# A change to a kernel

A Trainium2 kernel in Tile. Each change is traced through the code before it is run; then its result is given, and at the end why.

## The inputs

From the reference program:

~~~python
D_MODEL = 1024
BATCH = 1
SEQ = 512
DEPTH = 2
GLA_HEADS = 4
GLA_DK = 64
GLA_DV = 128
GLA_RANK = 16
GLA_TAU = 16.0
GLA_CHUNK = 64
DIFF_HEADS = 4
DIFF_DH = 64
DIFF_DV = 2 * DIFF_DH
Q_BLOCK = 128
REL_BUCKETS = 32
REL_MAX_DIST = 128
N_GROUPS = 4
EXPERTS_PER_GROUP = 8
N_EXPERTS = N_GROUPS * EXPERTS_PER_GROUP
TOP_K = 2
D_EXPERT = D_MODEL // 2
RMS_EPS = 1e-6
GLA_QK_W = GLA_HEADS * GLA_DK
GLA_V_W = GLA_HEADS * GLA_DV
DIFF_QK_W = DIFF_HEADS * 2 * DIFF_DH
DIFF_V_W = DIFF_HEADS * DIFF_DV
IN_SPLITS = (GLA_QK_W, GLA_QK_W, GLA_V_W, GLA_V_W, GLA_RANK, GLA_RANK,
             DIFF_QK_W, DIFF_QK_W, DIFF_V_W, D_MODEL, D_MODEL)
D_IN = GLA_QK_W * 2 + GLA_V_W * 2 + GLA_RANK * 2 + DIFF_QK_W * 2 + DIFF_V_W + D_MODEL * 2
kernel_name = 'hybrid_gla_diffattn_hmoe_encoder'
_drawn_inputs = setup_inputs
def setup_inputs(seed: int = 0) -> dict:
    key = jax.random.key(seed)
    ks = jax.random.split(key, 26)
    nrm = lambda k, shape, s: jax.random.normal(k, shape, jnp.float32) * s
    gain = lambda k, shape: 1.0 + 0.05 * jax.random.normal(k, shape, jnp.float32)
    D = D_MODEL
    return {
        'x': nrm(ks[0], (BATCH, SEQ, D), 1.0),
        'c': nrm(ks[1], (BATCH, D), 1.0),
        'w_ada': nrm(ks[2], (DEPTH, D, 6 * D), 0.5 * D ** -0.5),
        'b_ada': nrm(ks[3], (DEPTH, 6 * D), 0.01),
        'norm1_g': gain(ks[4], (DEPTH, D)),
        'norm2_g': gain(ks[5], (DEPTH, D)),
        'w_in': nrm(ks[6], (DEPTH, D, D_IN), D ** -0.5),
        'gla_w_up': nrm(ks[7], (DEPTH, 2, GLA_RANK, GLA_QK_W), GLA_RANK ** -0.5),
        'gla_b_up': nrm(ks[8], (DEPTH, 2, GLA_QK_W), 0.1),
        'gla_norm_g': gain(ks[9], (DEPTH, GLA_DV)),
        'diff_qnorm_g': gain(ks[10], (DEPTH, DIFF_DH)),
        'diff_knorm_g': gain(ks[11], (DEPTH, DIFF_DH)),
        'diff_lambda': nrm(ks[12], (DEPTH, 4, DIFF_DH), 0.1),
        'diff_subnorm_g': gain(ks[13], (DEPTH, DIFF_DV)),
        'rel_bias': nrm(ks[14], (REL_BUCKETS, DIFF_HEADS), 0.5),
        'w_branch_a': nrm(ks[15], (DEPTH, GLA_V_W, D), GLA_V_W ** -0.5),
        'w_branch_b': nrm(ks[16], (DEPTH, DIFF_V_W, D), DIFF_V_W ** -0.5),
        'w_out': nrm(ks[17], (DEPTH, D, D), D ** -0.5),
        'w_router_group': nrm(ks[18], (DEPTH, D, N_GROUPS), D ** -0.5),
        'b_router_group': nrm(ks[19], (DEPTH, N_GROUPS), 0.01),
        'w_router_expert': nrm(ks[20], (DEPTH, D, N_EXPERTS), D ** -0.5),
        'b_router_expert': nrm(ks[21], (DEPTH, N_EXPERTS), 0.01),
        'w_expert_in': nrm(ks[22], (DEPTH, N_EXPERTS, D, 2 * D_EXPERT), D ** -0.5),
        'w_expert_out': nrm(ks[23], (DEPTH, N_EXPERTS, D_EXPERT, D), D_EXPERT ** -0.5),
    }
def setup_inputs(seed=0):
    import zlib
    import numpy as np
    out = dict(_drawn_inputs(seed))
    spreads = {}
    factors = {'b_ada': 3.212,
     'gla_b_up': 5.709,
     'gla_norm_g': 4.387,
     'diff_qnorm_g': 8.0,
     'diff_knorm_g': 8.0,
     'diff_lambda': 5.984,
     'diff_subnorm_g': 4.096,
     'rel_bias': 2.711,
     'b_router_group': 8.0,
     'b_router_expert': 6.913}
    for name, (base, spread) in spreads.items():
        noise = np.random.default_rng([zlib.crc32(name.encode()), seed]).standard_normal(out[name].shape)
        drawn = base * np.exp(spread * noise) if base else spread * noise
        out[name] = __import__('jax').numpy.asarray(drawn.astype(out[name].dtype))
    for name, factor in factors.items():
        out[name] = (out[name] * factor).astype(out[name].dtype)
    return out
~~~

## The kernel

This version passes the check below. Parts that the changes do not touch are left out, as marked.

~~~python
import math
from contextlib import ExitStack
import concourse.bass as bass
import concourse.tile as tile
from concourse import mybir
from concourse.bass import ds
F32 = mybir.dt.float32
F32R = mybir.dt.float32r
BF16 = mybir.dt.bfloat16
I32 = mybir.dt.int32
U8 = mybir.dt.uint8
AF = mybir.ActivationFunctionType
ALU = mybir.AluOpType
AX = mybir.AxisListType
PSUM = bass.MemoryType.PSUM
DRAM = bass.MemoryType.DRAM
P = 128
D = 1024
S = 512
NT = S // P
KT = D // P
H = 4
NE = 32
CAP = 64
NSP = 16
NFIX = 4
NWIDE = 2
NPL = NE + NWIDE
# ... lines 29 to 34 left out
def build(tc, x_in, c_in, w_ada, b_ada, norm1_g, norm2_g, w_in, gla_w_up, gla_b_up, gla_norm_g,
          diff_qnorm_g, diff_knorm_g, diff_lambda, diff_subnorm_g, rel_bias,
          w_branch_a, w_branch_b, w_out, w_rg, b_rg, w_re, b_re, w1, w2, out, depth=2, dbg=None):
    nc = tc.nc
    top = ExitStack()
    def pool(name, side=None, space=None, bufs=1):
# ... lines 41 to 43 left out
        if space is not None:
# ... lines 45 to 48 left out
    wp = top.enter_context(pool("wp"))
    ps_m = top.enter_context(pool("ps_m", space=PSUM))
    ps_s = top.enter_context(pool("ps_s", space=PSUM))
    dr = top.enter_context(pool("dr", space=DRAM))
# ... lines 53 to 55 left out
    def s_bank(name):
        return ps_s.tile([P, 512], F32, tag="s", name=name, bufs=4)
    def const(shape, dt, name):
        return cp.tile(shape, dt, name=name, tag=name)
    ident = const([P, P], F32, "ident")
    nc.gpsimd.memset(ident, 0.0)
    nc.gpsimd.affine_select(ident, ident, pattern=[[-1, P]], compare_op=ALU.not_equal, fill=1.0,
# ... lines 63 to 74 left out
    for k, (step, chan, op) in enumerate([(1, -1, ALU.is_ge), (-1, 1, ALU.is_ge),
                                          (-1, 1, ALU.is_gt), (1, -1, ALU.is_gt)]):
        nc.gpsimd.affine_select(tri[:, k, :], tri[:, k, :], pattern=[[step, P]], compare_op=op, fill=0.0,
# ... lines 78 to 89 left out
    before = const([P, P], BF16, "before")
# ... lines 91 to 93 left out
    nc.gpsimd.affine_select(before, before, pattern=[[1, P]], compare_op=ALU.is_gt, fill=0.0,
                            base=0, channel_multiplier=-1)
    ip_cm = pool("ip")
    ip = ip_cm.__enter__()
    def iota(shape, name, pattern, base=0, chan=0):
        ti = ip.tile([P, 512], I32, tag="iota_i", name=f"{name}_i", bufs=2)
# ... lines 100 to 109 left out
    exp_no = slot_no[:, 0:NE]
    slot_1 = slot_no[:, 1:65]
    caps = iota([8], "caps", [[CAP, 8]], base=CAP)
    unit_no = slot_no[:, 0:NSP]
    pair_no = iota([8], "pair_no", [[2, 8]])
    tie = iota([NE], "tie", [[-1, NE]], base=NE - 1)
    nc.vector.tensor_scalar(tie[:, 0:NFIX], tie[:, 0:NFIX], float(1 << 20), None, op0=ALU.add)
    place = const([P, NPL], F32, "place")
    nc.vector.tensor_copy(place[:, 0:NFIX], exp_no[:, 0:NFIX])
    pv_ = place[:, NFIX:NFIX + 4 * NWIDE].rearrange("p (g c) -> p g c", c=4)
    for c_ in range(2):
# ... lines 121 to 126 stand in the diff
        rb = bp.tile([P, H * 32], F32, tag="acc", name="rb", bufs=2)
        nc.sync.dma_start(rb, rel_bias.rearrange("(o b) h -> o (b h)", o=1).broadcast_to([P, H * 32]))
        rb = rb.rearrange("p (b h) -> p h b", h=H)
        halves = []
        for half in range(2):
            F = wp.tile([P, H, 512], F32, tag="w", name=f"F{half}", bufs=NW)
            o = 512 * half - 511
            for (lo, b), (hi, _) in zip(BUCKETS[:-1], BUCKETS[1:]):
                lo, hi = max(lo, o), min(hi, o + 512)
                if lo < hi:
                    nc.scalar.activation(F[:, :, lo - o:hi - o], rb[:, :, b:b + 1].broadcast_to([P, H, hi - lo]), AF.Copy)
            if half == 1:
                nc.gpsimd.memset(F[:, :, 511:512], 0.0)
            halves.append(F)
        return halves
    def bias_store(halves):
        for half, F in enumerate(halves):
# ... lines 144 to 151 left out
    for l_ in range(2):
        nc.sync.dma_start(rows[24 + 32 * l_:56 + 32 * l_, :], b_ada[l_:l_ + 1, 0:4 * D].rearrange("o (k p) -> (o k) p", p=P))
# ... lines 154 to 157 left out
    p_ = s_bank("vecs_p")
    nc.tensor.transpose(p_[:, 0:88], rows[0:88, :], ident[0:88, 0:88])
    nc.vector.tensor_copy(vecs, p_[:, 0:88])
# ... lines 161 to 163 left out
    ct = pp.tile([P, KT], F32, name="ct")
# ... lines 165 to 168 left out
    gb = pp.tile([P, KT], F32, name="gb")
# ... lines 170 to 175 left out
    def ada_cols(l, j, tp, name):
        t = pp.tile([P, KT], F32, tag=name, name=name, bufs=1)
        v = tp.tile([P, D], F32, tag="bias", name=f"{name}_r", bufs=2)[0:KT, 0:P]
        nc.sync.dma_start(v, rows_d[j].rearrange("o (k p) -> (o k) p", p=P))
        p = s_bank(f"{name}_p")
        nc.tensor.transpose(p[:, 0:KT], v, ident[0:KT, 0:KT])
        nc.vector.tensor_tensor(t, p[:, 0:KT], bcol[:, l, 8 * j:8 * j + 8], op=ALU.add)
        return t
    rows_d = dr.tile([6, 1, D], F32, name="rows_d")
    def ada_ahead(l, j, ap, slot):
        acc = ap.tile([P, D], F32, tag="acc", name=f"acc{l}_{j}", bufs=2)
        for q in range(4):
            w = slot(f"wada{l}_{j}{q}").rearrange("p a n -> p (a n)").rearrange("p (k n) -> p k n", k=2)
# ... lines 189 to 195 left out
        def total():
            p = s_bank(f"acc{l}_{j}_p")
            for n in range(2):
                ns = slice(n * 512, (n + 1) * 512)
                nc.tensor.matmul(p[64 * n:64 * n + 1, :], ones[:, 0:1], acc[:, ns], start=True, stop=True)
            for n in range(2):
                ns, r_ = slice(n * 512, (n + 1) * 512), slice(64 * n, 64 * n + 1)
                nc.scalar.activation(acc[r_, ns], p[r_, :], AF.Copy)
# ... lines 204 to 212 left out
    def rstd_of(ss, n, tp):
# ... lines 214 to 218 left out
        yi = tp.tile([P, w_], I32, tag="rs_y", name="rs_y", bufs=1)
# ... lines 220 to 223 left out
        nc.vector.tensor_scalar(yi, ss.bitcast(I32), 1, None, op0=ALU.logical_shift_right)
# ... lines 225 to 239 left out
    def low_part(lo, src, hi, spare=None):
        flip[0] += 1
        if flip[0] % 4 == 0 if spare is None else spare:
# ... lines 243 to 249 left out
    def project(src, act, name, sp, natural, evac, ready=(), spare=0):
        nk = src.shape[0] // P
        banks = [mm_bank(f"{name}_b{j}") for j in range(4)]
        for q in range(nk // 4):
            w = ready[q] if q < len(ready) else load_w(src[q * 512:(q + 1) * 512].rearrange("(k p) n -> p k n", p=P), f"{name}_w{q}")
            for kk in range(4):
# ... lines 256 to 258 left out
                nc.scalar.activation(whi, w[:, kk, :], AF.Copy)
                low_part(wlo, w[:, kk, :], whi, k < spare if spare else None)
                ahi, alo = act(k)
                for j in range(4):
                    js = slice(j * P, (j + 1) * P)
# ... lines 264 to 269 left out
    xs = dr.tile([NT, P, D], F32, name="xs")
    x_src = x_in.rearrange("o (t p) d -> (o t) p d", p=P)
    shift = {0: pp.tile([P, KT], F32, name="shift0")}
    gain = {0: pp.tile([P, KT], F32, name="gain0")}
    first_ada, first_w = [], []
    ss0 = ap0.tile([P, NT], F32, name="ss0")
    def load_quarter(q):
        w = ap0.tile([P, KT, 2, 256], F32, tag="w0", name=f"wada0_q{q}", bufs=4)
        for a in range(2):
            for i, j in enumerate((1, 0)):
# ... lines 280 to 282 left out
        first_ada.append(w)
# ... lines 284 to 286 left out
    for q in range(4):
        load_quarter(q)
        if q % 2 == 0:
            w = wp.tile([P, 4, 512], F32, tag="w", name=f"qk0_w{q}", bufs=NW)
            first_w.append(w)
# ... lines 292 to 295 left out
    def add_quarter(q):
        acc = ap0.tile([P, 2, 256], F32, tag="acc", name=f"acc0_q{q}", bufs=2)
        for k in range(KT):
# ... lines 299 to 314 left out
    for l in range(depth):
        lam_init = 0.8 - 0.6 * math.exp(-0.3 * l)
        slot_h = lambda dt, nm: pp.tile([P, 512], dt, tag="h", name=nm, bufs=2 * KT)
# ... lines 318 to 329 left out
        with pool(f"n1_{l}") as n1:
            def across(k):
                p = s_bank(f"xT{l}_{k}")
                for t in range(NT):
                    src = xn[t // 2][:, t % 2, :] if l == 0 else x[:, t, :]
                    ins = nc.tensor.transpose(p[:, t * P:(t + 1) * P], src[:, k * P:(k + 1) * P], ident)
# ... lines 336 to 355 left out
                    xg_[k] = n1.tile([P, S], F32, tag="xg", name=f"xg{l}_{k}", bufs=KT)
# ... lines 357 to 367 left out
            def first_qk():
# ... lines 369 to 390 left out
                V, G = nc.vector, nc.gpsimd
# ... lines 392 to 530 left out
            th = g.tile([P, 512], F32, tag="on", name=f"th{l}_{j}", bufs=2)
# ... lines 532 to 542 left out
        def out_norm(po, gain, name, wpool, oT, h, nb):
            sq = wpool.tile([P, NT, P], F32, tag="on", name=f"{name}_sq", bufs=nb)
# ... lines 545 to 549 left out
            on = wpool.tile([P, NT, P], F32, tag="on", name=f"{name}_on", bufs=nb)
# ... lines 551 to 553 left out
            pt = s_bank(f"{name}_T")
# ... lines 555 to 558 left out
        def gla_decays(h):
            n_ = f"g{l}_{h}"
# ... lines 561 to 595 left out
        def gla_chunks(h, qdT, kiT, dec):
            n_ = f"g{l}_{h}"
# ... lines 598 to 626 left out
        def gla_out(h, qdT, aT, st, so):
            n_ = f"g{l}_{h}"
# ... lines 629 to 640 left out
        now = gla_decays(0)
# ... lines 642 to 652 left out
        for h in range(H):
            next_vector()
            got = gla_chunks(h, *now)
            next_vector()
            if h + 1 < H:
                now = gla_decays(h + 1)
# ... lines 659 to 679 left out
        nc.vector.tensor_reduce(le, lp, axis=AX.X, op=ALU.add)
# ... lines 681 to 700 left out
        for h in range(H):
            n_ = f"a{l}_{h}"
# ... lines 703 to 707 left out
            for c_ in range(2):
                cs = slice(h * P + 64 * c_, h * P + 64 * c_ + 64)
                for src, nm in ((dq, "q"), (dk, "k")):
                    pt = s_bank(f"{n_}_t{nm}{c_}")
                    nd = a.tile([P, NT, 2, 64], F32, tag="on", name=f"{n_}_{nm}n{c_}", bufs=5)
                    nc.vector.tensor_tensor(
                        nd, src[:, :, cs].rearrange("p t (o d) -> p t o d", o=1).broadcast_to([P, NT, 2, 64]),
                        ss8[:, 0 if nm == "q" else 1, :, 2 * h + c_].rearrange(
                            "p (t o d) -> p t o d", o=1, d=1).broadcast_to([P, NT, 2, 64]), op=ALU.mult)
                    for t in range(NT):
                        nc.tensor.transpose(pt[:, t * P:(t + 1) * P], nd[:, t].rearrange("p o d -> p (o d)"), ident)
                    hi_ = a.tile([P, S], F32R, tag=nm + "h", name=f"{n_}_{nm}h{c_}", bufs=2)
                    if nm == "q":
                        lo_ = a.tile([P, S], F32R, tag="ql", name=f"{n_}_ql{c_}", bufs=2)
                        nc.scalar.activation(hi_, pt, AF.Copy, scale=gqk)
                        nc.vector.scalar_tensor_tensor(lo_, pt, gqk, hi_.bitcast(F32), op0=ALU.mult, op1=ALU.subtract)
                        qh.append(hi_)
                        ql.append(lo_)
                    else:
                        nc.scalar.activation(hi_, pt, AF.Copy)
                        nc.vector.tensor_tensor(hi_[64:128], pt[64:128], hi_[64:128].bitcast(F32), op=ALU.subtract)
                        kk_.append(hi_)
            po = s_bank(f"{n_}_o")
            for qt in range(NT):
                m_ = f"{n_}_{qt}"
                mx = a.tile([P, 2], F32, tag="mx", name=f"{m_}_mx", bufs=3)
                sm = a.tile([P, 2], F32, tag="sm", name=f"{m_}_sm", bufs=3)
                es = []
                for c_ in range(2):
                    pl = s_bank(f"{m_}_l{c_}")
                    qs = slice(qt * P, (qt + 1) * P)
                    nc.tensor.matmul(pl, qh[c_][:, qs], kk_[c_], start=True, stop=False)
                    nc.tensor.matmul(pl, ql[c_][:, qs], kk_[c_], start=False, stop=True)
                    e = a.tile([P, S], F32, tag="e", name=f"{m_}_e{c_}", bufs=4)
# ... lines 742 to 746 left out
                    es.append(e)
# ... lines 748 to 751 left out
                pw = s_bank(f"{m_}_w")
                for k in range(NT):
                    nc.tensor.transpose(pw[:, k * P:(k + 1) * P], es[0][:, k * P:(k + 1) * P], ident)
                wT = a.tile([P, S], F32, tag="on", name=f"{m_}_wT", bufs=5)
                nc.scalar.activation(wT, pw, AF.Copy)
# ... lines 757 to 759 left out
            for i in range(2):
                obT[i][h] = slot_o(F32R, f"obT{l}_{i}{h}")
            out_norm(po, sbg.rearrange("p (o d) -> p o d", o=1).broadcast_to([P, NT, P]), f"{n_}_n", a, obT, h, 5)
        def gate(c0, dst, slot, name):
            for n in range(2):
# ... lines 765 to 767 left out
                project(w_in[l, :, c0 + 512 * n:c0 + 512 * (n + 1)], hact, f"{name}{l}_{n}", d1, False, evac)
        ta, tb, mh, ml = [None] * KT, [None] * KT, [None] * KT, [None] * KT
        gate(3104, ta, slot_b, "ga")
        for n in range(2):
# ... lines 772 to 774 left out
            project(w_branch_a[l, :, 512 * n:512 * (n + 1)], lambda k: (oaT[0][k], oaT[1][k]),
                    f"ya{l}_{n}", d1, False, evac)
# ... lines 777 to 793 left out
        for n in range(2):
            def evac(j, bank, n=n):
# ... lines 796 to 798 left out
                mh[k] = slot_a(F32R, f"mh{l}_{k}")
                ml[k] = (slot_a if k == 0 else slot_b)(F32R, f"ml{l}_{k}")
                nc.scalar.activation(mh[k], ta[k], AF.Copy)
                low_part(ml[k], ta[k], mh[k])
            project(w_branch_b[l, :, 512 * n:512 * (n + 1)], lambda k: (obT[0][k], obT[1][k]),
                    f"yb{l}_{n}", d1, False, evac)
        wr = rw.tile([P, KT, 36], F32, name="wr")
# ... lines 806 to 813 left out
        shT = e_.tile([P, KT, 36], F32, tag="tm", name=f"shT{l}", bufs=2)
        p = s_bank(f"brs{l}_p")
        nc.vector.tensor_tensor(shT, wr, sh2c.rearrange("p (k o) -> p k o", o=1).broadcast_to([P, KT, 36]), op=ALU.mult)
        nc.vector.tensor_reduce(brs, shT.rearrange("p k n -> p n k"), axis=AX.X, op=ALU.add)
# ... lines 818 to 831 left out
        R = ea.tile([P, NT, NE], F32, name="R")
        G = ea.tile([P, NT, NE], F32, name="G")
        turn_D = [0]
        def slot_D(dt, shape, name):
            turn_D[0] += 1
            return (ea if turn_D[0] % 2 else mp).tile(shape, dt, tag="Dt", name=name, bufs=1)
        def evac_x(n):
            def evac(j, bank):
                ns = slice(512 * n, 512 * (n + 1))
                tm = e_.tile([P, 512], F32, tag="tm", name=f"tm{l}_{n}{j}", bufs=2)
# ... lines 842 to 844 left out
        project(w_out[l, :, 0:512], lambda k: (mh[k], ml[k]), f"wo{l}_0", d1, True, evac_x(0))
        lgt = rw.tile([P, NT, 36], F32, name=f"lgt{l}", tag="lgt")
        ss = rw.tile([P, NT], F32, name=f"ss2_{l}", tag="ss2")
        hT, xG, hh, hl = ({} for _ in range(4))
        for what, t, n in ((hT, 0, 0), (hT, 1, 0), (hT, 2, 0), (hT, 3, 0), (xG, 0, 0), (xG, 0, 1), (hT, 0, 1), (hT, 1, 1),
                           (xG, 1, 0), (xG, 1, 1), (hT, 2, 1), (hT, 3, 1), (xG, 2, 0), (xG, 2, 1), (xG, 3, 0), (xG, 3, 1)):
            what[t, n] = slot_h(F32, f"{'hT' if what is hT else 'xG'}{l}_{t}{n}n")
        lg0 = rw.tile([P, NT, 36], F32, name=f"lg0_{l}", tag="lg0")
        ssh = rw.tile([P, 2, NT], F32, name=f"ssh_{l}", tag="ssh")
        def scaled(t, n):
            ns = slice(512 * n, 512 * (n + 1))
            nc.scalar.activation(hT[t, n], x[:, t, ns], AF.Square, accum_out=ssh[:, n, t:t + 1])
            nc.vector.tensor_tensor(xG[t, n], x[:, t, ns], G2[:, ns], op=ALU.mult)
        def turned(t, n):
            pt = s_bank(f"hT{l}_{t}{n}p")
            for k in range(4):
                ins = nc.tensor.transpose(pt[:, k * P:(k + 1) * P], xG[t, n][:, k * P:(k + 1) * P], ident)
                if n:
                    tc.keep_in_program_order(ins)
            nc.scalar.activation(hT[t, n], pt, AF.Copy)
        def route(pr, t, n):
            for k in range(4):
                ins = nc.tensor.matmul(pr, hT[t, n][:, k * P:(k + 1) * P], wr[:, 4 * n + k, :], start=(k == 0), stop=(k == 3))
                if n:
                    tc.keep_in_program_order(ins)
# ... lines 870 to 872 left out
        def logits(t):
            pr = s_bank(f"router{l}_{t}")[:, 0:36]
            route(pr, t, 1)
            nc.vector.tensor_tensor(lgt[:, t, :], pr, lg0[:, t, :], op=ALU.add)
            nc.vector.scalar_tensor_tensor(lgt[:, t, :], lgt[:, t, :], ss[:, t:t + 1], brs, op0=ALU.mult, op1=ALU.add)
        def normed(t):
            for n in range(2):
                ns = slice(512 * n, 512 * (n + 1))
                if t < 2:
                    hn = xG[t, n]
                    nc.vector.scalar_tensor_tensor(hn, xG[t, n], ss[:, t:t + 1], sh2[:, ns], op0=ALU.mult, op1=ALU.add)
                else:
# ... lines 885 to 890 stand in the diff
                nc.gpsimd.tensor_tensor(hl[t, n], hn, hh[t, n].bitcast(F32), op=ALU.subtract)
        tt = nc.vector.tensor_tensor
        rmax = lambda o, i: nc.vector.tensor_reduce(o, i, axis=AX.X, op=ALU.max)
        rsum = lambda o, i: nc.vector.tensor_reduce(o, i, axis=AX.X, op=ALU.add)
        bc3 = lambda ap, n: ap.rearrange("p (t o) -> p t o", o=1).broadcast_to([P, ap.shape[1], n])
        row3 = lambda ap, nt, n: ap.rearrange("p (o n) -> p o n", o=1).broadcast_to([P, nt, n])
        in_groups = lambda ap: ap.rearrange("p t (g e) -> p t g e", g=4)
        def both(a, b):
# ... lines 899 to 901 left out
        def assign(a, b, make, before_it):
            nt = b - a
            vt = lambda nm, n, dt=F32: make(nt * n, nm, dt).rearrange("p (t n) -> p t n", t=nt)
            def first_max(dst, val, top, n, tmp, nm):
                tt(tmp, val, bc3(top, n), op=ALU.is_equal)
                tt(tmp, tmp, row3(down8[:, 8 - n:8], nt, n), op=ALU.mult)
                mx_ = make(nt, nm)
# ... lines 909 to 915 left out
            es_, ev = in_groups(vt(f"es_{a}", 32)), vt(f"ev{a}", 8)
            tt(es_, in_groups(lgt[:, a:b, 4:36]), both(ohg, ev)[0], op=ALU.mult)
            rsum(ev, es_.rearrange("p t g e -> p t e g"))
# ... lines 919 to 927 left out
            Mh = vt(f"Mh{a}", NE, BF16)
# ... lines 929 to 931 left out
        def counts(d):
            a, Mhs = d["a"], d["Mh"]
            d["bank"] = bank = s_bank(f"rank{l}_{a}")
            for t in range(a, a + 2):
                o_ = bank[:, (t - a) * NE:(t - a + 1) * NE]
# ... lines 937 to 939 left out
        def ranks(d, R_):
            nc.vector.scalar_tensor_tensor(R_, d["bank"][:, 0:2 * NE].rearrange("p (t e) -> p t e", t=2), 1.0, d["all"],
                                           op0=ALU.add, op1=ALU.mult)
        def gates(d, G_):
            a, make, ohg, t8 = d["a"], d["make"], d["ohg"], d["t8"]
            ge = d["t4"]
            tt(ge, d["gl"], bc3(d["gm"], 4), op=ALU.subtract)
            nc.scalar.activation(ge, ge, AF.Exp)
            pg = make(2, f"pg{a}")
            rsum(pg, ge)
            nc.vector.reciprocal(pg, pg)
            ex = d["mk"]
            tt(ex, d["ev"], bc3(d["m1"], 8), op=ALU.subtract)
            nc.scalar.activation(ex, ex, AF.Exp)
            se, p2 = make(2, f"se{a}"), make(2, f"p2{a}")
            rsum(se, ex)
            nc.vector.reciprocal(se, se)
            tt(p2, d["m2"], d["m1"], op=ALU.subtract)
            nc.scalar.activation(p2, p2, AF.Exp)
            tt(p2, p2, se, op=ALU.mult)
            den = make(2, f"den{a}")
            tt(den, se, p2, op=ALU.add)
            nc.vector.reciprocal(den, den)
            tt(den, den, pg, op=ALU.mult)
            tt(se, se, den, op=ALU.mult)
            tt(p2, p2, den, op=ALU.mult)
            gk = d["e2"]
            tt(gk, d["oh1"], bc3(se, 8), op=ALU.mult)
            tt(t8, d["oh2"], bc3(p2, 8), op=ALU.mult)
            tt(gk, gk, t8, op=ALU.add)
            tt(in_groups(G_), *both(ohg, gk), op=ALU.mult)
        def one_hot(D_, R_, n):
            return nc.vector.tensor_tensor(
                D_.rearrange("p (e s) -> p e s", e=n),
                R_.rearrange("p (e o) -> p e o", o=1).broadcast_to([P, n, CAP]),
                slot_1.rearrange("p (o s) -> p o s", o=1).broadcast_to([P, n, CAP]), op=ALU.is_equal)
        def gather_into(bank, k, D_, W, ts):
            for t in ts:
                for kk in range(2):
                    n_, k_ = divmod(k + kk, 4)
                    cs = slice(k_ * P, (k_ + 1) * P)
                    o_ = bank[:, kk * W:(kk + 1) * W]
                    ins = nc.tensor.matmul(o_, hh[t, n_][:, cs], D_[t], start=(t == 0 and kk == 0), stop=False)
                    if t < 2:
                        tc.keep_in_program_order(ins)
                    nc.tensor.matmul(o_, hl[t, n_][:, cs], D_[t], start=False, stop=(t == NT - 1 and kk == 1))
# ... lines 986 to 989 left out
        for q in (1, 0):
            w = load_w(w_out[l, q * 512:(q + 1) * 512, 512:1024].rearrange("(k p) n -> p k n", p=P), f"wo{l}_1w{q}")
            for kk in range(4):
# ... lines 993 to 999 left out
                nc.scalar.activation(whi, w[:, kk, :], AF.Copy)
# ... lines 1001 to 1003 left out
        def products(j, lo, hi):
            js = slice(j * P, (j + 1) * P)
            for i in range(lo, hi):
                k = (i + 4) % KT
                three(banks[j], (mh[k][:, js], ml[k][:, js]), wo[k], i == 0, i == KT - 1)
            if hi == KT:
# ... lines 1010 to 1012 left out
        if dbg == "mix":
            for j in range(NT):
                products(j, 0, KT)
        else:
            pr0 = s_bank(f"router{l}_h")
            early = lambda t: route(pr0[:, t * 36:(t + 1) * 36], t, 0)
# ... lines 1019 to 1022 left out
            early(0)
            early(1)
# ... lines 1025 to 1027 left out
            early(2)
            early(3)
# ... lines 1030 to 1043 left out
            early = assign(0, 2, lambda n, nm, dt=F32: ea.tile([P, n], dt, name=nm), [])
            D0 = slot_D(F32R, [P, NT, 256], f"D{l}_0")
            gbank = {}
            def begin(k):
                gbank[k] = mm_bank(f"m{l}_0_g{k}")
                gather_into(gbank[k], k, [D0[:, 0, :], D0[:, 1, :]], 256, (0, 1))
# ... lines 1050 to 1054 left out
            counts(early)
            products(3, 7, 8)
            ranks(early, R[:, 0:2])
            for t in range(2):
                hot = one_hot(D0[:, t, :], R[:, t, 0:4], 4)
# ... lines 1060 to 1079 left out
        m_cm = pool(f"m_{l}")
        m = m_cm.__enter__()
        tok_no = m.tile([P, S], F32, name="tok_no")
        oh_p = m.tile([P, NPL, NE], F32, name="oh_p")
        eid = m.tile([P, NPL], I32, name="eid")
        oh_u = m.tile([P, NSP, NE], F32, name="oh_u")
        base = m.tile([P, NSP], F32, name="base")
        uid = m.tile([P, NSP], I32, name="uid")
        npair = m.tile([P, 1], I32, name="npair")
# ... lines 1089 to 1091 left out
        mp = mp_cm.__enter__()
        tok_i = mp.tile([P, S], I32, tag="Sm", name=f"tok_i{l}", bufs=2)
        nc.gpsimd.iota(tok_i, pattern=[[1, S]], base=1, channel_multiplier=0)
        nc.gpsimd.tensor_copy(tok_no, tok_i)
        late = assign(2, 4, lambda n, nm, dt=F32: r.tile([P, n], dt, name=nm), early["Mh"])
        counts(late)
        pk_ = late["bank"]
        for t in range(NT):
            nc.tensor.matmul(pk_[:, 2 * NE:3 * NE], ones_h, late["Mh"][t], start=(t == 0), stop=(t == NT - 1))
        normed(2)
        normed(3)
        ranks(late, R[:, 2:4])
        def select(oh, n, name):
            picked = []
            for src, nm in ((R, "R"), (G, "G")):
                t2 = mp.tile([P, 4, NT, NE], F32, tag="t2", name=f"{name}_t2{nm}", bufs=1)[:, 0:n]
                nc.vector.tensor_tensor(t2, src.rearrange("p (o t) e -> p o t e", o=1).broadcast_to([P, n, NT, NE]),
                                        oh.rearrange("p n (o e) -> p n o e", o=1).broadcast_to([P, n, NT, NE]), op=ALU.mult)
                d = mp.tile([P, 4, NT], F32, tag="c" + nm, name=f"{name}_c{nm}", bufs=2)[:, 0:n]
                nc.vector.tensor_reduce(d, t2, axis=AX.X, op=ALU.add)
                picked.append(d.rearrange("p n t -> p t n"))
            return picked
        def order():
            cnt, key, rk = (r.tile([P, NE], F32, name=nm) for nm in ("cnt", "key", "rk"))
            nc.vector.tensor_copy(cnt, pk_[:, 2 * NE:3 * NE])
            nc.vector.scalar_tensor_tensor(key, cnt, float(NE), tie, op0=ALU.mult, op1=ALU.add)
            sq_ = slot_D(F32, [P, NE, NE], f"sq_{l}")
            across = lambda ap, n: ap.rearrange("p (o e) -> p o e", o=1).broadcast_to([P, n, NE])
            along = lambda ap, n: ap.rearrange("p (e o) -> p e o", o=1).broadcast_to([P, n, NE])
            tt(sq_, across(key, NE), along(key, NE), op=ALU.is_gt)
            rsum(rk, sq_)
            tt(oh_p, across(rk, NPL), along(place, NPL), op=ALU.is_equal)
            ef = r.tile([P, NPL], F32, name="ef")
            for p0, n in ((NPL - NE, NE), (0, NPL - NE)):
                tt(sq_[:, 0:n], oh_p[:, p0:p0 + n], across(exp_no, n), op=ALU.mult)
                rsum(ef[:, p0:p0 + n], sq_[:, 0:n])
            nc.vector.tensor_copy(eid, ef)
            ext, un = r.tile([P, NE], F32, name="ext"), r.tile([P, NE], F32, name="un")
            nc.vector.tensor_scalar(ext, rk, float(NFIX), float(CAP), op0=ALU.is_ge, op1=ALU.mult)
            nc.vector.tensor_scalar(un, rk, float(NFIX + NWIDE), None, op0=ALU.is_lt)
            tt(ext, ext, un, op=ALU.mult)
            tt(cnt, cnt, ext, op=ALU.subtract)
            u3 = mp.tile([P, NE, 8], F32, tag="Sm", name=f"u3_{l}", bufs=2)
            tt(u3, cnt.rearrange("p (e o) -> p e o", o=1).broadcast_to([P, NE, 8]),
               caps.rearrange("p (o k) -> p o k", o=1).broadcast_to([P, NE, 8]), op=ALU.is_gt)
            rsum(un, u3)
            ca, cb = r.tile([P, NE], F32, name="ca"), r.tile([P, NE], F32, name="cb")
            nc.vector.tensor_copy(ca, un)
            sft = 1
            while sft < NE:
                nc.vector.tensor_copy(cb[:, 0:sft], ca[:, 0:sft])
                tt(cb[:, sft:NE], ca[:, sft:NE], ca[:, 0:NE - sft], op=ALU.add)
                ca, cb = cb, ca
                sft *= 2
            ue = lambda ap: ap.rearrange("p (o e) -> p o e", o=1).broadcast_to([P, NSP, NE])
            uj = lambda ap: ap.rearrange("p (j o) -> p j o", o=1).broadcast_to([P, NSP, NE])
# ... lines 1148 to 1153 left out
            nc.vector.tensor_scalar(base, base, 1.0, float(CAP), op0=ALU.add, op1=ALU.mult)
            tt(oh_u, ue(exp_no), uj(uf), op=ALU.is_equal)
            uq = mp.tile([P, NSP, NE], F32, tag="Sm", name=f"uq_{l}", bufs=2)
# ... lines 1157 to 1160 left out
            nc.vector.tensor_scalar(uf, uf, float(NE - 1), None, op0=ALU.min)
            nc.vector.tensor_copy(uid, uf)
            u8 = r.tile([P, 8], F32, name="u8")
            nc.vector.tensor_scalar(u8, pair_no, ca[:, NE - 1:NE], None, op0=ALU.is_lt)
            nf = r.tile([P, 1], F32, name="nf")
            rsum(nf, u8)
            nc.vector.tensor_copy(npair, nf)
        def holds(Gc, n, name):
            tgs = mp.tile([P, NT, 10], F32R, tag="tgs", name=f"{name}_tgs", bufs=2)
            nc.vector.tensor_copy(tgs[:, :, 0], tok_id)
            nc.vector.tensor_copy(tgs[:, :, 1], tok_id)
# ... lines 1172 to 1194 stand in the diff
        def place_for(name):
            n = turn[0]
            turn[0] += 1
            pl, tag, nb = first_tags[n] if n < len(first_tags) else tags[(n - len(first_tags)) % len(tags)]
            return pl.tile([P, 2, D], F32, tag=tag, name=name, bufs=nb)
        def part(wd, e, rs, cs, t_):
            v = t_.rearrange("p a d -> p (a d)").rearrange("p (k n) -> p k n", n=cs.stop - cs.start)
            if isinstance(e, int):
# ... lines 1203 to 1207 left out
        def ahead(wd, e, name):
            held = {}
            def rows(k, n):
                q = k // 2
                if q not in held:
                    held[q] = part(wd, e, slice(q * 256, (q + 1) * 256), slice(0, D), place_for(f"{name}{q}"))
                return held[q][:, k % 2, 512 * n:512 * (n + 1)]
            return rows
        def by_columns(wd, e, name):
            held = {}
            def rows(k, n):
                if n not in held:
                    held[n] = part(wd, e, slice(0, 512), slice(512 * n, 512 * (n + 1)), place_for(f"{name}{n}"))
                return held[n][:, k, :]
            return rows
        def one_by_one(wd, e, buf):
            def rows(k, n):
                if n == 0:
                    nc.sync.dma_start(buf, wd[l][ds(e, 1), k * P:(k + 1) * P, :].rearrange("e p n -> p (e n)"))
# ... lines 1227 to 1240 stand in the diff
                        steps.pop(0)()
                    self.pgu = [mm_bank(f"{name}_gu{n_}") for n_ in range(2)]
                pgu = self.pgu
                for k in range(lo, hi):
                    if steps and k and k % 2 == 0:
                        steps.pop(0)()
                    ws = [[w(k, n_) for w in self.w1s] for n_ in range(2)]
                    for n_ in range(2):
                        for i, h_ in enumerate(self.hs):
                            nc.tensor.matmul(pgu[n_][h_, :], xg[:, k, d0 + h_.start:d0 + h_.stop],
# ... lines 1251 to 1265 stand in the diff
                nc.scalar.activation(self.h, pgu[0], AF.Silu)
                nc.vector.scalar_tensor_tensor(self.h, self.h, gt, pgu[1], op0=ALU.mult, op1=ALU.mult)
            def turn(self):
                ph = s_bank(f"{self.name}_hT")
                for k in range(4):
                    nc.tensor.transpose(ph[:, k * P:(k + 1) * P], self.h[:, k * P:(k + 1) * P], ident)
                self.hT = mp.tile([P, 512], F32, tag="hTe", name=f"{self.name}_hTe", bufs=2)
                nc.scalar.activation(self.hT, ph, AF.Copy)
            def result(self):
# ... lines 1275 to 1277 left out
                if self.split:
# ... lines 1279 to 1281 left out
                for n, k, i in order_:
                    h_ = self.hs[i]
                    nc.tensor.matmul(py[n][h_, :], self.hT[:, k * P + h_.start:k * P + h_.stop],
                                     self.w2s[i](k, n), start=(k == 0), stop=(k == 3))
                for n in range(2):
                    self.parted(py, n)
            def parted(self, py, n):
                ym = sh2
                if n == 0:
                    y = mp.tile([P, 2, D], F32R, tag="y", name=f"{self.name}_y", bufs=2)
                    self.yh, self.yl = y[:, 0, :], y[:, 1, :]
                ns = slice(512 * n, 512 * (n + 1))
                nc.vector.tensor_tensor(ym[:, ns], py[n], g2b[:, ns], op=ALU.mult)
                nc.scalar.activation(self.yh[:, ns], ym[:, ns], AF.Copy)
                if self.split:
                    nc.vector.tensor_tensor(self.yl[:, ns], ym[:, ns], self.yh[:, ns].bitcast(F32), op=ALU.subtract)
                else:
                    low_part(self.yl[:, ns], ym[:, ns], self.yh[:, ns])
            def add(self, t, n):
                ns = slice(512 * n, 512 * (n + 1))
                pc_ = s_bank(f"{self.name}_c{t}{n}")
                nc.tensor.matmul(pc_, self.Sm[:, t * P:(t + 1) * P], self.yh[:, ns], start=True, stop=False)
                nc.tensor.matmul(pc_, self.Sm[:, t * P:(t + 1) * P], self.yl[:, ns], start=False, stop=True)
                nc.vector.tensor_tensor(x[:, t, ns], x[:, t, ns], pc_, op=ALU.add)
            def combine(self, ts):
# ... lines 1307 to 1330 stand in the diff
            return [weights(p_, s_, [0] if big and s_ == 0 else [2 * s_, 2 * s_ + 1]) for s_ in range(n // 2)]
        def weights(p_, s_, cs):
            es_ = [p_ + c if p_ < NFIX else nc.sync.value_load(eid[0:1, p_ + c:p_ + c + 1], min_val=0, max_val=NE - 1) for c in cs]
# ... lines 1334 to 1340 stand in the diff
                with tc.For_i(0, n_more, 1) as it:
                    nm = f"m{l}_d"
                    es_ = [nc.sync.value_load(uid[0:1, ds(it * 2 + i, 1)], min_val=0, max_val=NE - 1) for i in range(2)]
                    Rc, Gc = select(oh_u[:, ds(it * 2, 2), :], 2, nm)
# ... lines 1345 to 1365 stand in the diff
                        for w in u.w2s:
                            w(k, 0)
                    us[1].hidden(0, 2)
                elif u.split:
                    u.hidden(0, 4)
                    last.combine(range(NT))
                    u.hidden(4)
# ... lines 1373 to 1392 stand in the diff
            ns = slice(512 * n, 512 * (n + 1))
            for t in range(NT):
                last.add(t, n)
                dst = xs[t] if l + 1 < depth else out[0, t * P:(t + 1) * P, :]
                nc.sync.dma_start(dst[:, ns], x[:, t, ns])
        mp_cm.__exit__(None, None, None)
        r_cm.__exit__(None, None, None)
        m_cm.__exit__(None, None, None)
# ... lines 1401 to 1415 left out
def kernel(**inputs):
# ... lines 1417 to 1421 left out
    for name in _INS:
        a = _np.ascontiguousarray(inputs[name])
        arrays[f"in_{name}_dram"] = a
        args.append(nc.dram_tensor(f"in_{name}_dram", a.shape, mybir.dt.from_np(a.dtype), kind="ExternalInput").ap())
    for i, (shape, dtype) in enumerate(_OUTS):
        args.append(nc.dram_tensor(f"out_{i}_dram", shape, mybir.dt.from_np(_np.dtype(dtype)),
# ... lines 1428 to 1432 left out
~~~

## The check

Each version is built for the chip and then run in the instruction-level simulator with its race detector on. The run must end, and the outputs must be finite and agree with the reference within bounds. A version can fail by a data race, a semaphore race, a deadlock, NaN or inf, wrong values, a read of memory that it has not written, or a refusal by the build. The simulator fills memory that was never written with NaN and refuses most reads of bytes that still belong to an earlier tile. Tile gives a tile its slot at its first write; tiles of one tag take their slots in the order in which the code first writes them, while other ready work may be reordered; a deadlock over slots is found when the kernel is built. The race detector takes semaphore waits and drains, with what follows from them, as order. Queue order serves between TensorE's matmuls and transposes, except in the row-tile case below; on another engine it does not order a compute instruction's write after an earlier compute instruction's read, whatever the distance. It also counts as data races, when nothing orders them, two engines on one PSUM bank and 32-partition quadrant, reads included; two matmuls from different row tiles of one tiling mode into one bank and quadrant; and two Pool instructions in which different Q7 cores both read or both write the same 16 partitions, the cores being counted from each operand's start partition. A wait on an engine's compute instruction covers its earlier compute instructions. Most reads of SBUF or PSUM bytes last written under another tensor's name are refused, padding included.

## Change 1, to the kernel above

~~~diff
--- before.py
+++ after.py
@@ -121,6 +121,12 @@
         nc.vector.tensor_copy(pv_[:, :, c_], exp_no[:, NFIX:NFIX + NWIDE])
     nc.vector.tensor_copy(pv_[:, :, 2:4], exp_no[:, NFIX + NWIDE:NFIX + 3 * NWIDE].rearrange("p (g c) -> p g c", c=2))
     nc.vector.tensor_copy(place[:, NFIX + 4 * NWIDE:NPL], exp_no[:, NFIX + 3 * NWIDE:NE])
+    hrow = [[dr.tile([S + 1, 512], F32, name=f"hrow{l_}_{n}") for n in range(2)] for l_ in range(2)]
+    zt = ip.tile([P, 512], I32, tag="iota_i", name="zeros", bufs=2).bitcast(F32)
+    nc.gpsimd.memset(zt, 0.0)
+    for l_ in range(2):
+        for n in range(2):
+            nc.gpsimd.dma_start(hrow[l_][n][0:1, :], zt[0:1, :])
     ip_cm.__exit__(None, None, None)
     skew = dr.tile([H, P, SPAN], F32, name="skew")
     def bias_table(bp):
@@ -885,6 +891,7 @@
                     hn = mp.tile([P, 512], F32, tag="sg", name=f"hn{l}", bufs=2) if t == NT - 1 and n else xG[t, n]
                     nc.scalar.activation(hn, xG[t, n], AF.Copy, scale=ss[:, t:t + 1])
                     nc.gpsimd.tensor_tensor(hn, hn, sh2[:, ns], op=ALU.add)
+                nc.gpsimd.dma_start(hrow[l][n][1 + t * P:1 + (t + 1) * P, :], hn)
                 hh[t, n] = slot_h(F32R, f"hh{l}_{t}{n}")
                 hl[t, n] = slot_h(F32R, f"hl{l}_{t}{n}")
                 nc.scalar.activation(hh[t, n], hn, AF.Copy)
@@ -1172,23 +1179,50 @@
             nc.vector.tensor_copy(tgs[:, :, 2:2 + n], Gc)
             nc.vector.tensor_tensor(tgs[:, :, 2 + n:2 + 2 * n], Gc, tgs[:, :, 2:2 + n].bitcast(F32), op=ALU.subtract)
             return tgs
-        def gather(Rc, n, name, steps=None):
+        def hots(Rc, n, name, ts, Dt=None):
+            Dt = Dt or slot_D(F32R, [P, NT, 256], f"{name}_D")
+            for t in ts:
+                ins = one_hot(Dt[:, t, 0:n * CAP], Rc[:, t, :], n)
+            return Dt, ins
+        def gather(n, name):
             W = n * CAP
-            begun = 2 if steps is not None else 0
-            Dt = D0 if begun else slot_D(F32R, [P, NT, 256], f"{name}_D")
-            for t in range(begun, NT):
-                ins = one_hot(Dt[:, t, 0:W], Rc[:, t, :], n)
             xg = mp.tile([P, KT, 256], F32, tag="xg", name=f"{name}_x", bufs=2)
             def step(k):
-                pg_ = gbank[k] if begun else s_bank(f"{name}_g{k}")
-                gather_into(pg_, k, [Dt[:, t, 0:W] for t in range(NT)], W, range(begun, NT))
+                pg_ = gbank[k]
+                gather_into(pg_, k, [D0[:, t, 0:W] for t in range(NT)], W, range(2, NT))
                 nc.scalar.activation(xg[:, k:k + 2, 0:W], pg_[:, 0:2 * W].rearrange("p (k s) -> p k s", k=2), AF.Copy)
-            if steps is None:
-                for k in range(0, KT, 2):
-                    step(k)
-            else:
-                steps += [lambda k=k: step(k) for k in range(0, KT, 2)]
-            return Dt, xg, ins
+            return xg, [lambda k=k: step(k) for k in range(0, KT, 2)]
+        def marks(Dt, tgs, n, s_, name):
+            d0 = P * s_
+            pi = s_bank(f"{name}_i")
+            for t in range(NT):
+                nc.tensor.matmul(pi[:, 0:2 + 2 * n], Dt[:, t, d0:d0 + P], tgs[:, t, 0:2 + 2 * n], start=(t == 0), stop=(t == NT - 1))
+            tok = mp.tile([P, 1], F32, tag="tok", name=f"{name}_tok", bufs=4)
+            gt = mp.tile([P, 1], F32, tag="gt", name=f"{name}_gt", bufs=4)
+            nc.vector.tensor_copy(tok, pi[:, 0:1])
+            for i in range(2):
+                g0, h_ = 2 + 2 * s_ + i, slice(64 * i, 64 * i + 64)
+                nc.vector.tensor_reduce(gt[h_], pi[h_, g0:g0 + n + 1:n], axis=AX.X, op=ALU.add)
+            return tok, gt
+        def fetch(tok, name):
+            idx = mp.tile([P, 1], I32, tag="idx", name=f"{name}_idx", bufs=2)
+            nc.vector.tensor_copy(idx, tok)
+            rows_ = []
+            for n_ in range(2):
+                rows_.append(slot_h(F32, f"{name}_r{n_}"))
+                nc.gpsimd.indirect_dma_start(out=rows_[n_], out_offset=None, in_=hrow[l][n_],
+                                             in_offset=bass.IndirectOffsetOnAxis(ap=idx, axis=0))
+            return rows_
+        def bring(got, name):
+            xg = mp.tile([P, KT, 256], F32, tag="xg", name=f"{name}_x", bufs=2)
+            for s_, (_, _, rows_) in enumerate(got):
+                for n_ in range(2):
+                    pt = s_bank(f"{name}_xT{s_}{n_}")
+                    for k in range(4):
+                        nc.tensor.transpose(pt[:, k * P:(k + 1) * P], rows_[n_][:, k * P:(k + 1) * P], ident)
+                    nc.scalar.activation(xg[:, 4 * n_:4 * n_ + 4, s_ * P:(s_ + 1) * P],
+                                         pt.rearrange("p (k s) -> p k s", k=4), AF.Copy)
+            return xg
         turn = [0]
         tags = [(wa, "wa", NWA)] * NWA + [(wb, "wb", NWB)] * NWB + [(wp, "w", NW)] * NW
         first_tags = tags[:NWA] + tags[-NW:] + tags[NWA:NWA + NWB] + [(mp, "xg", 2), (mp, "y", 2), (mp, "y", 2)]
@@ -1227,14 +1261,13 @@
                 return buf[:, 512 * n:512 * (n + 1)]
             return rows
         class Slots:
-            def __init__(self, w1s, w2s, got, s_, name, split=False):
+            def __init__(self, w1s, w2s, s_, name, split=False):
                 self.split = split
-                self.w1s, self.w2s, self.got, self.s_, self.name = w1s, w2s, got, s_, name
+                self.w1s, self.w2s, self.s_, self.name = w1s, w2s, s_, name
                 ne = len(w1s)
                 self.hs = [slice(i * P // ne, (i + 1) * P // ne) for i in range(ne)]
             def hidden(self, lo=0, hi=KT):
-                Dt, xg, tgs, n = self.got
-                d0, name = P * self.s_, self.name
+                xg, d0, name = self.xg, P * self.s_, self.name
                 if lo == 0:
                     if steps:
                         steps.pop(0)()
@@ -1251,15 +1284,9 @@
                                              ws[n_][i], start=(k == 0), stop=(k == KT - 1))
                 if hi < KT:
                     return
-                pi = s_bank(f"{name}_i")
-                for t in range(NT):
-                    nc.tensor.matmul(pi[:, 0:2 + 2 * n], Dt[:, t, d0:d0 + P], tgs[:, t, 0:2 + 2 * n], start=(t == 0), stop=(t == NT - 1))
-                tok = mp.tile([P, 1], F32, tag="tok", name=f"{name}_tok", bufs=2)
-                gt = mp.tile([P, 1], F32, tag="gt", name=f"{name}_gt", bufs=2)
-                nc.vector.tensor_copy(tok, pi[:, 0:1])
-                for i in range(2):
-                    g0, h_ = 2 + 2 * self.s_ + i, slice(64 * i, 64 * i + 64)
-                    nc.vector.tensor_reduce(gt[h_], pi[h_, g0:g0 + n + 1:n], axis=AX.X, op=ALU.add)
+                if self.marks is None:
+                    self.marks = marks(D0, tgs0, 4, self.s_, name)
+                tok, gt = self.marks
                 self.Sm = mp.tile([P, S], F32R, tag="Sm", name=f"{name}_S", bufs=2)
                 nc.vector.tensor_scalar(self.Sm, tok_no, tok, None, op0=ALU.is_equal)
                 self.h = mp.tile([P, 512], F32, tag="sg", name=f"{name}_sg", bufs=2)
@@ -1307,24 +1334,16 @@
                 for t in ts:
                     for n in range(2):
                         self.add(t, n)
-        def group(p_):
+        def start(p_):
             nm = f"m{l}_{p_}"
             n = min(4, NPL - p_)
-            if p_ < NFIX:
-                Rc, Gc = R[:, :, 0:4], G[:, :, 0:4]
-            else:
-                Rc, Gc = select(oh_p[:, p_:p_ + n, :], n, nm)
-            big = NFIX <= p_ < NFIX + 4 * NWIDE
-            if big:
+            Rc, Gc = select(oh_p[:, p_:p_ + n, :], n, nm)
+            if NFIX <= p_ < NFIX + 4 * NWIDE:
                 nc.vector.tensor_scalar(Rc[:, :, 1], Rc[:, :, 1], float(CAP), None, op0=ALU.subtract)
-            *got, ins = gather(Rc, n, nm, steps if p_ < NFIX else None)
-            if p_ < NFIX:
-                with tc.issue_after(ins.ins):
-                    gates(early, G[:, 0:2])
-                    gates(late, G[:, 2:4])
-                    order()
-            got = (*got, holds(Gc, n, nm), n)
-            return got
+            return hots(Rc, n, nm, range(NT))[0], holds(Gc, n, nm), n, nm
+        def find(Dt, tgs, n, nm):
+            got = [marks(Dt, tgs, n, s_, f"{nm}{s_}") for s_ in range(n // 2)]
+            return [(*m_, fetch(m_[0], f"{nm}{s_}")) for s_, m_ in enumerate(got)]
         def passes(p_):
             n = min(4, NPL - p_)
             big = NFIX <= p_ < NFIX + 4 * NWIDE
@@ -1334,7 +1353,7 @@
             nm = f"m{l}_{p_}{s_}"
             return Slots([ahead(w1, e, f"{nm}_w1{i}") for i, e in enumerate(es_)],
                          [(by_columns if p_ + 2 >= NPL else ahead)(w2, e, f"{nm}_w2{i}") for i, e in enumerate(es_)],
-                         None, s_, nm, p_ + 2 >= NPL)
+                         s_, nm, p_ + 2 >= NPL)
         def rest():
             n_more = nc.values_load(npair[0:1, 0:1], min_val=0, max_val=8)
             with tc.If(n_more > 0):
@@ -1345,21 +1364,34 @@
                     for i in range(2):
                         nc.vector.tensor_scalar(Rc[:, :, i], Rc[:, :, i], base[:, ds(it * 2 + i, 1)], None, op0=ALU.subtract)
                     bufs = (G2, mp.tile([P, 2, D], F32, tag="y", name=f"{nm}_w", bufs=2)[:, 0, :])
+                    got = find(hots(Rc, 2, nm, range(NT))[0], holds(Gc, 2, nm), 2, nm)
                     u = Slots([one_by_one(w1, e, b) for e, b in zip(es_, bufs)],
-                              [one_by_one(w2, e, b) for e, b in zip(es_, bufs)], (*gather(Rc, 2, nm)[:2], holds(Gc, 2, nm), 2), 0, nm)
+                              [one_by_one(w2, e, b) for e, b in zip(es_, bufs)], 0, nm)
+                    u.xg, u.marks = bring(got, nm), got[0][:2]
                     u.hidden()
                     u.turn()
                     u.result()
                     u.combine(range(NT))
         steps = []
         groups = [0, 12, 4, 16, 20, 8, 24, 28, 32]
-        todo, us = group(groups[0]), passes(groups[0])
+        _, ins = hots(R[:, :, 0:4], 4, f"m{l}_0", range(2, NT), D0)
+        with tc.issue_after(ins.ins):
+            gates(early, G[:, 0:2])
+            gates(late, G[:, 2:4])
+            order()
+        tgs0 = holds(G[:, :, 0:4], 4, f"m{l}_0")
+        xg, steps = gather(4, f"m{l}_0")
+        us = passes(groups[0])
+        for u in us:
+            u.xg, u.marks = xg, None
         last = None
         for gi in range(len(groups)):
-            for u in us:
-                u.got = todo
             now = us
             for s_, u in enumerate(now):
+                more_ = s_ == len(now) - 1 and gi + 1 < len(groups)
+                if more_:
+                    nxt = start(groups[gi + 1])
+                mid = lambda: find(*nxt) if more_ else None
                 if gi == 0 and s_ == 0:
                     u.hidden()
                     for k in (0, 2):
@@ -1373,20 +1405,24 @@
                     u.turn()
                     last = None
                 else:
-                    u.hidden(2 if gi == 0 else 0)
+                    u.hidden(2 if gi == 0 else 0, 5)
+                    got = mid()
+                    u.hidden(5)
                 if last:
                     last.combine((0, 1))
                 if not u.split:
                     u.turn()
                 if last:
                     last.combine((2, 3))
-                if s_ == len(now) - 1 and gi + 1 < len(groups):
+                if more_:
                     us = passes(groups[gi + 1])
                     if gi == 5:
                         for w, k in [(w, k) for k in (0, 2) for w in u.w2s] + [(w, k) for k in (0, 2) for w in us[0].w1s]:
                             w(k, 0)
                         rest()
-                    todo = group(groups[gi + 1])
+                    xg = bring(got, f"m{l}_{groups[gi + 1]}")
+                    for s2, v in enumerate(us):
+                        v.xg, v.marks = xg, got[s2][:2]
                 u.result()
                 last = u
         for n in range(2):
~~~

### Trace

1. The hunks, in order.
- Setup: four DRAM tiles `hrow` [513, 512] F32 in `dr`; `zt` takes an `iota_i` slot of `ip`; Pool memset, then four Pool DMAs fill row 0.
- `normed`: a Pool DMA copies `hn` to rows 1+128t..128+128t of `hrow[l][n]`.
- `gather` is replaced by `hots` (tag `Dt`), `gather` for group 0 only, `marks` (bank tag `s`, `tok`/`gt` now bufs 4), `fetch` (`idx`, indirect DMA into tag `h`) and `bring` (transposes into `xg`).
- `Slots` loses `got`; `hidden` calls `marks(D0, tgs0, ...)` only where `self.marks is None`.
- `group` becomes `start` (select, hots, holds) plus `find` (marks, fetch).
- `rest` uses hots, find and bring.
- The main loop calls `start` before the last Slots' `hidden`, `find` between `hidden(.., 5)` and `hidden(5)`, and `bring` after `passes`.

2. Does row 0 have a writer before the indirect reads, and do four DRAM names get four buffers? `dr` is opened with `bufs=1`. `cnt, key, rk = (r.tile([P, NE], F32, name=nm) ...)` keeps `cnt` and `key` alive together in the passing code, so a name without a tag gives its own tag. The memset covers all of `zt`, and Tile orders the DMA after the memset and before the release of `ip`. Rows 1..512 come from t = 0..3, last range 385..512. All 513 rows are written, under the names that are read.

3. Are the indices in range? `tok_no` starts at 1, and `Sm` compares `tok` to it, so an empty slot gives 0 and a full one 1..512. Index 0 reads the zero row. The line defining `tok_id` is left out; its values must match `tok_no` for the unchanged `Sm`. The copy `idx` <- `tok` is F32 to I32 on VectorE, the same form as `nc.vector.tensor_copy(eid, ef)`. An indirect DMA belongs on GpSimd, as the Trainium skill states for DMA. `rows_` and `hrow` are both F32, so there is no cast.

4. Can the extra reader of `hn` upset tag `h`? There are 16 slots. `hh[1,0]` may need the slot of `xG[0,0]`, which now waits for the DMA of that tile to row 1. That DMA depends only on `hn` and precedes in code. There is no cycle, merely a later release. `fetch` then takes four `h` slots after the gather steps, all popped in `u0.hidden()`: one at k = 0 and one each at k = 2, 4, 6. The `hh`/`hl` readers are finished by code order before any `fetch`.

5. Are `tok` and `gt` enough at bufs 4? For a middle group, the two marks of the current group may be live when `find` makes two more: four. At gi = 5, `rest` adds one when the current ones have been used in `Sm`: two or three. The count holds.

6. PSUM tag `s`, bufs 4: `find` opens one bank for each s_, freed by the copy and the two reduces. `bring` opens at most four banks in turn, each freed by its activation. By number alone this fits. The order in which these banks are first written still has to be set against the `Dt` slots.

7. `Dt` slots. `return (ea if turn_D[0] % 2 else mp).tile(shape, dt, tag="Dt", name=name, bufs=1)` gives one slot in `ea` and one in `mp`.
- Call 1: `D0 = slot_D(...)`, slot in `ea`.
- `hots(..., range(2, NT), D0)` passes `D0`, so it makes no call.
- Call 2: `sq_` in `order()`, slot in `mp`.
- Call 3: `hots(Rc, n, nm, range(NT))` inside `start(12)`, slot in `ea`, the slot of `D0`.
No other call shows in the printed lines; some of `order` and of the lines before it are left out.

8. When is `D0` last read? The printed readers are the early gathers, the steps in `u0.hidden()`, and `marks(D0, tgs0, 4, self.s_, name)` for u0 and for u1, since `u.xg, u.marks = xg, None` for both. The u1 call sits at the end of `hidden`, past `if hi < KT: return`.

9. The first trip by hand, gi = 0.
- s_ = 0: `more_` is False; `u.hidden()` runs all eight k and `marks` for u0; `us[1].hidden(0, 2)` returns early.
- s_ = 1: `more_` is True, `nxt = start(12)`. Its `one_hot` into the third `Dt` must wait until `D0` is released.
- `u.hidden(2, 5)` returns early without marks.
- `got = mid()` runs `find(*nxt)`: `pi = s_bank("m0_120_i")`, with matmuls that read the third `Dt`.
- `u.hidden(5)` does k = 5..7, and only then u1's `marks`: another `s_bank`, with matmuls that read `D0`.

10. Can the scheduler run u1's marks first, since their inputs are ready? Both `pi` tiles have tag `s`, and tiles of one tag are first written in code order. The first write of u1's `pi` therefore comes after the first write of `find`'s `pi`. The latter needs the third `Dt`, which needs the release of `D0`, which needs u1's marks. The ring closes: `D0` release -> `one_hot` of group 12 -> `find`'s bank -> u1's bank -> last read of `D0`. The two free banks left in `s` do not help, because the order and not the number blocks. `tok` repeats the same order. In the old code `todo = group(groups[gi + 1])` stood after the whole of `u.hidden`, so `D0` had no later reader there.

11. Later trips: call 4, `start(4)`, takes the `mp` slot, whose `sq_` has been read. From then on every `Dt` is finished in `find` before the next `start`. `tgs` (bufs 2) holds `tgs0` and group 12's tile together, which fits. Only the first trip is stuck. `xg` is written at the place of the former gather, and the transposes are F32 into F32 banks with `ident`.

12. Weighing: DRAM order, index range, `h`, `tok`, `xg` and dtypes close. The slot ring on `D0` is certain on every schedule, unless a left-out line makes one more `slot_D` call and shifts the parity. It would be met while Tile assigns slots at build, before any data runs. The forecast is a deadlock.

Verdict before the run: it deadlocks (chance of passing: 13 in 100).

### Result

The version deadlocked.

~~~text
DeadlockException: Deadlock detected!
Tile m0_4_tgs_5197 (needed by I-5198, InstTensorCopy from kernel.py::1177) is waiting for a slot of tag 'tgs' of pool 'mp_0' (bufs=2); all of that tag's slots are held by m0_0_tgs_4653, m0_12_tgs_4827.
Tile m0_12_D_4822 (needed by I-4823, InstTensorTensor from kernel.py::979) is waiting for a slot of tag 'Dt' of pool 'ea_0' (bufs=1); all of that tag's slots are held by D0_0_4329.
Tile m0_20_t2G_5889 (needed by I-5890, InstTensorTensor from kernel.py::1115) is waiting for a slot of tag 't2' of pool 'mp_0' (bufs=1); all of that tag's slots are held by m0_20_t2R_5885.
Tile m0_20_cR_5887 (needed by I-5888, InstTensorReduce from kernel.py::1118) is waiting for a slot of tag 'cR' of pool 'mp_0' (bufs=2); all of that tag's slots are held by m0_12_cR_4816, m0_16_cR_5514.
Tile m0_120_w112_5084 (needed by I-5085, InstDMACopy from kernel.py::1240) is waiting for a slot of tag 'w' of pool 'wp' (bufs=4); all of that tag's slots are held by m0_01_w200_5025, m0_120_w101_5070, m0_120_w102_5082, m0_120_w111_5072.
If the tiles on a line above must be live at the same time, raise bufs= for their tag or give some of them another tag.
  line 1465, in kernel: with tile.TileContext(nc) as tc:
~~~

## Trying a fix

Step 10 found it: `m0_12_D_4822`, needed by I-4823, waits for `D0_0_4329`, whose last reader, the second Slots' `marks`, stands after `find`. The `tgs` line, `m0_4_tgs_5197` behind `m0_0_tgs_4653`, hangs on that same reader. Its marks must precede `start`.

~~~diff
--- before.py
+++ after.py
@@ -1391,4 +1391,6 @@
                 more_ = s_ == len(now) - 1 and gi + 1 < len(groups)
                 if more_:
+                    if u.marks is None:
+                        u.marks = marks(D0, tgs0, 4, u.s_, u.name)
                     nxt = start(groups[gi + 1])
                 mid = lambda: find(*nxt) if more_ else None
~~~

The bank, `tok` and `gt` of the second Slots now come before those of `find`, and all four gather steps were popped in the first `hidden`, so `D0` and `tgs0` are released without group 12. Four `tok` and four `gt` tiles suffice. No space is added. The indirect DMA, its row order in DRAM and the slots of `h` and `xg` remain untried in a finished run, and one of them may show a hidden fault. Chance of passing: 73 in 100.

The patched version passed the check.

The run confirms that reading the second Slots' marks early opens the ring; untried on a chip. The patch cures the fault and keeps the change. It only moves the making of that bank, `tok` and `gt` ahead of `start`. "Its marks must precede `start`" is too strong: `start` opens no `s` bank, so by the printed code a place between `start` and `mid()` would likely serve too.

## Why change 1 failed

The deciding rule is Tile's: tiles of one tag are first written in code order, so a free slot does not let a later tile pass a blocked one. The code's part is `slot_D`, with `bufs=1` in each pool. What protected these lines before was the place of `todo = group(groups[gi + 1])`, after the whole of the second Slots' `hidden`.

On a chip. The build stops while the instructions are being ordered, so no program exists and nothing reaches a chip.

The trace in hindsight. Steps 7 to 10 decided it, and the message confirms the blocked pair of `Dt` tiles; the link through the `s` banks it does not print. Step 4 misplaces the pops: where `lo == 0` the printed `hidden` has `steps.pop(0)()` twice, once as the last line of the diff's hunk and once as the line printed after it, so the four steps run as two before k = 0, one at k = 2 and one at k = 4. All four are still in u0's `hidden`, so that step's conclusion stands.

One number is unsupported: step 10, "The two free banks left in `s`". `find`'s two `pi` tiles are unwritten at that point and hold no slot, so "two" does not follow. The argument rests on order and stands without it. Step 7's "makes no call" assumed that `Dt or` takes `D0` as true; the reported pool `ea_0` settles that, and with it the doubt of steps 7 and 12 about parity in left-out lines. Step 3 left `tok_id` open; the pass of the patched version agrees with it.

To carry over. When a change moves a tile's making ahead of a neighbour's last phase, find which old tile holds the slot it needs (here by counting the calls of the alternating `slot_D`). Then check that no reader of the old tile has to wait for the new one, either directly or because a tile it needs stands, in its own tag, behind a first write that needs the new tile.
